# A change to a kernel

A Trainium2 kernel in Tile. Each change is traced through the code before it is run; then its result is given, and at the end why.

## The inputs

From the reference program:

~~~python
D_MODEL = 1024
BATCH = 1
SEQ = 512
DEPTH = 1
GRID_W = 64
CTX_LEN = 256
N_Q_HEADS = 8
N_KV_HEADS = 2
HEAD_DIM = 64
GROUP = N_Q_HEADS // N_KV_HEADS
ATTN_DIM = N_Q_HEADS * HEAD_DIM
KV_DIM = N_KV_HEADS * HEAD_DIM
CONV_DIM = D_MODEL - ATTN_DIM
MIX_DIM = ATTN_DIM + CONV_DIM
CONV_K = 3
OFF_K = ATTN_DIM
OFF_V = OFF_K + KV_DIM
OFF_B = OFF_V + KV_DIM
OFF_C = OFF_B + CONV_DIM
OFF_U = OFF_C + CONV_DIM
MIX_IN_DIM = OFF_U + CONV_DIM
D_FF = 2816
N_MOD = 9
ROPE_THETA = 10000.0
Q_BLOCK = 128
ATTN_SCALE = HEAD_DIM ** -0.5
EPS = 1e-6
D_MIX = D_MODEL
RET_HEADS = 4
RET_WIDTH = D_MIX // 2
RET_DK = RET_WIDTH // RET_HEADS
RET_DV = RET_WIDTH // RET_HEADS
GLA_HEADS = 4
GLA_WIDTH = D_MIX - RET_WIDTH
GLA_DV = GLA_WIDTH // GLA_HEADS
GLA_DK = GLA_DV // 2
GLA_RANK = 16
GLA_GATE_NORM = 16.0
CHUNK = 64
ROPE_BASE = 10000.0
N_KEYS = 128
N_EXPERTS = N_KEYS * N_KEYS
PEER_HEADS = 8
PEER_TOPK = 16
PEER_DQ = 256
PEER_BLOCK = 128
N_MOD_2 = 6
IN_COLS = sum(IN_SIZES)
def setup_inputs(seed=0):
    out = dict(first_inputs(seed))
    for name, value in second_inputs(seed + 1).items():
        if name != "x":
            out[name + "_2"] = value
    return out
def setup_inputs(seed=0):
    import zlib
    import numpy as np
    out = dict(_drawn_inputs(seed))
    spreads = {}
    factors = {'norm_ffn1': 4.836,
     'q_norm': 8.0,
     'k_norm': 8.0,
     'attn_out_norm': 3.888,
     'conv_out_norm': 3.896,
     'norm_ffn2': 5.283,
     'norm1_w_2': 5.11,
     'norm2_w_2': 4.561,
     'gla_gk_bias_f_2': 7.121,
     'gla_gk_bias_b_2': 7.716,
     'norm_f_w_2': 2.837}
    for name, (base, spread) in spreads.items():
        noise = np.random.default_rng([zlib.crc32(name.encode()), seed]).standard_normal(out[name].shape)
        drawn = base * np.exp(spread * noise) if base else spread * noise
        out[name] = __import__('jax').numpy.asarray(drawn.astype(out[name].dtype))
    for name, factor in factors.items():
        out[name] = (out[name] * factor).astype(out[name].dtype)
    return out
~~~

## The kernel

This version passes the check below. Parts that the changes do not touch are left out, as marked.

~~~python
from contextlib import ExitStack
from itertools import chain
import numpy as np
import concourse.bass as bass
import concourse.tile as tile
from concourse import mybir
F32 = mybir.dt.float32
F16 = mybir.dt.float16
U32 = mybir.dt.uint32
I32 = mybir.dt.int32
AF = mybir.ActivationFunctionType
ALU = mybir.AluOpType
AX = mybir.AxisListType.X
MUL, ADD, SUB = ALU.mult, ALU.add, ALU.subtract
P = 128
D = 1024
KT = 8
T = 512
NT = 4
TC = 256
DFF = 2816
NJ = 22
EPS = 1e-6
NEG = -3.0e38
WS = 64.0
AS = 0.125
US = 4.0
GS = 16.0
GW = 32768.0
EX = 32
NPRE, NRES, LEAD = 48, 2, 14
TAIL = 8
NSPM = 4
NUP, NROW = 8, 6
NTR, GF = 12, 42
PRE = (4, 2, 2)
# ... lines 37 to 43 stand in the diff
    i = np.arange(P)[None, :]
    f = np.float32
    c["ident"] = (i == j).astype(f)
    c["iota"] = np.broadcast_to(i, (P, P)).astype(f)
    c["le"] = (j <= i).astype(f)
    c["lemid"] = (j <= i).astype(f) - (j <= 63).astype(f)
    c["ge"] = (j >= i).astype(f)
    c["gemid"] = (j >= i).astype(f) - (j >= 64).astype(f)
    c["gt"] = (j > i).astype(f)
    c["lt"] = (j < i).astype(f)
    c["relf"] = np.maximum(i - j, 0).astype(f)
    c["relb"] = np.maximum(j - i, 0).astype(f)
    c["qdf"] = np.broadcast_to(i + 1, (P, P)).astype(f)
    c["qdb"] = np.broadcast_to(P - i, (P, P)).astype(f)
    c["kcol"] = np.concatenate([127 - j, j, 255 - j, 127 - j, j, 128 + j, 0 * j + 128, 0 * j], 1).astype(f)
    t = np.arange(T)
    row, col = (t // 64).astype(f), (t % 64).astype(f)
    def rope(nf):
        inv = (f(10000.0) ** (-np.arange(nf, dtype=f) / f(nf))).astype(f)
        ang = np.concatenate([row[:, None] * inv, col[:, None] * inv], 1).astype(f)
        return [a.reshape(NT, P, 2 * nf).transpose(1, 0, 2).reshape(P, -1).astype(f) for a in (np.cos(ang), np.sin(ang))]
    c["cos1"], c["sin1"] = rope(16)
    c["cos2"], c["sin2"] = rope(32)
    off, arrs, o = {}, [], 0
    for k, v in c.items():
        off[k] = (o, v.shape[1])
        o += v.shape[1]
        arrs.append(v)
    return np.ascontiguousarray(np.concatenate(arrs, 1)), off
class Stop(Exception):
    pass
class Rot:
    def __init__(self, items):
        self.items, self.i = items, 0
    def __call__(self):
        r = self.items[self.i % len(self.items)]
        self.i += 1
        return r
def shp(ap, shape):
    if len(shape) == 1:
        return ap
    names = "abcde"[:len(shape)]
    return ap.rearrange(f"p ({' '.join(names)}) -> p {' '.join(names)}", **dict(zip(names, shape)))
class Buf:
    def __init__(self, ap, off, n):
        self.ap, self.off, self.n = ap, off, n
    def f(self, *shape, at=0):
        n = int(np.prod(shape))
        assert at + n <= self.n
        return shp(self.ap[:, at:at + n], shape)
    def h(self, *shape, at=0):
        n = int(np.prod(shape))
        assert at % 2 == 0 and n % 2 == 0 and at + n <= 2 * self.n
        return shp(self.ap[:, at // 2:(at + n) // 2].bitcast(F16), shape)
    def u(self, *shape, at=0):
        n = int(np.prod(shape))
        return shp(self.ap[:, at:at + n].bitcast(U32), shape)
NARENA = 51900
def build(tc, A, cst, coff, out, stop=None, dbg=None):
    global _es
    nc = tc.nc
    es = _es = ExitStack()
    sb = es.enter_context(tc.tile_pool(name="sb", bufs=1))
    psp = es.enter_context(tc.tile_pool(name="psp", bufs=1, space=bass.MemoryType.PSUM))
    drp = es.enter_context(tc.tile_pool(name="drp", bufs=1, space=bass.MemoryType.DRAM))
    es.enter_context(tc.manual_schedule())
    es.enter_context(nc.allow_non_contiguous_dma(reason="strided weight tiles"))
    V, S, G, PE, SP = nc.vector, nc.scalar, nc.gpsimd, nc.tensor, nc.sync
    arena = sb.tile([P, NARENA], F32, name="arena")
    holes = [(0, NARENA)]
    def al(n, top=False):
        n = -(-n // 8) * 8
        for i in (range(len(holes) - 1, -1, -1) if top else range(len(holes))):
            o, m = holes[i]
            if m >= n:
                if top:
                    holes[i] = (o, m - n)
                    b = Buf(arena[:, o + m - n:o + m], o + m - n, n)
                else:
                    holes[i] = (o + n, m - n)
                    b = Buf(arena[:, o:o + n], o, n)
                if holes[i][1] == 0:
                    holes.pop(i)
                return b
        raise MemoryError(f"arena: {n} wanted, {holes}")
    def fr(*bs):
        for b in bs:
            holes.append((b.off, b.n))
        holes.sort()
        i = 0
        while i + 1 < len(holes):
            if holes[i][0] + holes[i][1] == holes[i + 1][0]:
                holes[i] = (holes[i][0], holes[i][1] + holes[i + 1][1])
                holes.pop(i + 1)
# ... lines 138 to 151 left out
    def mm(o, l, r, start=True, stop=True):
        PE.matmul(o, l, r, start=start, stop=stop)
    def tr(o, i):
        PE.transpose(o, i, (ident if i.dtype == F32 else ident16)[:i.shape[0], :i.shape[0]])
    def mm3(o, ws, xs, first=True, last=True):
        n = len(ws)
        for k in range(n):
            (wh, wl), (xh, xl) = ws[k], xs[k]
            mm(o, wh, xh, first and k == 0, False)
            mm(o, wh, xl, False, False)
            mm(o, wl, xh, False, last and k == n - 1)
# ... lines 163 to 191 left out
    def pump_load():
        while q_load and stg_free:
            key, fn = q_load.pop(0)
            staged[key] = stg_free.pop(0)
            fn(staged[key])
            q_split.append(key)
    def pump_raw():
        while q_raw and raw_free:
            key, fn = q_raw.pop(0)
            staged[key] = raw_free.pop(0)
# ... lines 202 to 204 left out
    def pump_start():
# ... lines 206 to 208 left out
        key = q_split.pop(0)
        b, s = staged.pop(key), spl_free.pop(0)
# ... lines 211 to 213 left out
        ops.extend((True, lambda c=c: act(hi[:, c], raw[:, c], scale=sc_)) for c in cs)
        ops.extend((False, lambda c=c: stt(lo[:, c], raw[:, c], sc_, hi[:, c], MUL, SUB)) for c in cs)
        def fin():
            ready[key] = s
            stg_free.append(b)
            pump_load()
        ops.append((False, fin))
    def pump_one():
        pump_start()
        if ops:
            ops.pop(0)[1]()
            if len(ops) == 1:
                ops.pop(0)[1]()
    def pump_hi():
        pump_start()
        while ops and ops[0][0]:
            ops.pop(0)[1]()
    def pump_lo():
        while ops:
            ops.pop(0)[1]()
    def pump_split(n=99):
        pump_start()
        while n > 0 and ops:
# ... lines 237 to 240 left out
    def need(key):
        while key not in ready:
# ... lines 243 to 249 left out
    def done_raw(key):
        raw_free.append(staged.pop(key))
        pump_raw()
    def done(key):
        spl_free.append(ready.pop(key))
    def ring(lst, n, size=2048):
        while len(lst) > n:
            fr(lst.pop())
        while len(lst) < n:
            lst.append(al(size))
    def wload(key, w, r0, nk, c0, ncol, scale=WS):
        src = w[r0:r0 + nk * P, c0:c0 + ncol].rearrange("(k p) c -> p k c", p=P)
        info[key] = (nk * ncol, scale)
        q_load.append((key, lambda b: SP.dma_start(b.f(nk, ncol), src)))
    def rload(key, eng):
        kind, c, h = key
        src = W["w_ada" if kind == "ada" else "w_mod_2"][512 * h:512 * h + 512, 512 * c:512 * c + 512]
        q_raw.append((key, lambda b: eng.dma_start(b.f(4, 512), src.rearrange("(k p) c -> p k c", p=P))))
# ... lines 268 to 338 left out
    def ssq(r_, src, first, e=None):
        if first:
            act(r_, src, AF.Square)
        else:
            t = tmp()[:, :src.shape[-1]]
            act(t, src, AF.Square)
            tt(r_, r_, t, ADD, e)
    def rstd(r_, n, bank):
        b = bank[:, :r_.shape[-1]]
        mm(b, ones, r_)
        act(r_, b, AF.Sqrt, bias=eps, scale=1.0 / n)
        V.reciprocal(r_, r_)
# ... lines 351 to 359 left out
    def modnorm_g(src, r_, mc, m, i_sh, j, hi, lo):
        late = None
        for k in range(KT):
            t = tmp()[:, :src.shape[-1]]
            add = m[:, 8 * i_sh + k, j:j + 1]
            stt(t, src[:, k], mcv[:, mc, k:k + 1], r_, MUL, MUL)
# ... lines 366 to 372 left out
        for _ in modnorm_g(*args):
# ... lines 374 to 377 left out
        for _ in range(n):
# ... lines 379 to 381 left out
        for _ in g:
            pass
    def norm_mod(src, N, bank, r_, g, m, i_sh, i_sc, j, dst, mc):
        for k in range(KT):
            ssq(r_, src[:, k, :], k == 0)
        rstd(r_, D, bank)
        coef(mc, g, m, i_sc, j)
        modnorm(src, r_, mc, m, i_sh, j, *dst)
# ... lines 390 to 414 left out
    def mods_half(key):
# ... lines 416 to 426 left out
        if h == 1:
            pend.append((kind, c, na))
# ... lines 429 to 437 left out
    def mhook():
        if pend:
            mods_fin(*pend.pop())
        if items and items[0] in staged:
            mods_half(items.pop(0))
# ... lines 443 to 446 left out
    for n, c in enumerate((0, 1, 3)):
        b, b2 = banks[2 * n], banks[2 * n + 1]
        for k in range(KT):
            mm(b[0:2], scv[:, k, 0:2], need_raw(("ada", c, k // 4)).f(4, 512)[:, k % 4], k == 0, k == KT - 1)
# ... lines 451 to 456 left out
        if n == 0:
            mods_fin(*pend.pop())
# ... lines 459 to 486 left out
    def kouter(jobs, mid=None):
        for k in range(KT):
            if k == 4 and mid:
                mid()
            for o, w, x in jobs:
                (wh, wl), (xh, xl) = w[k], x[k]
                mm(o, wh, xh, k == 0, False)
                mm(o, wh, xl, False, False)
                mm(o, wl, xh, False, k == KT - 1)
    def ffn(tag, ctx, hook, mid=None):
# ... lines 497 to 500 left out
        for ch in range(11):
# ... lines 502 to 507 left out
            for jj in range(2):
# ... lines 509 to 516 left out
                acts.append(al(N))
# ... lines 518 to 596 left out
    def mix_norm(cs):
        if cs is XC:
            while pend:
                mods_fin(*pend.pop())
# ... lines 601 to 605 left out
    if items[0][2]:
        mods_half(items.pop(0))
    while pend:
        mods_fin(*pend.pop())
    macc = [b_h.f(512), b_h.f(512, at=512)]
    ffn_out("f1o", acts, True, mcv[:, 2, :], mcv[:, 3, :], mhook, mix_norm)
    while len(items) > 16:
        mhook()
    ring(raw_free, 0)
    while pend:
        mods_fin(*pend.pop())
# ... lines 617 to 638 left out
    tbk, rbk, gbk = Rot(banks[0:4]), Rot(banks[4:6]), Rot([banks[2], banks[3], banks[0], banks[1]])
# ... lines 640 to 647 left out
    def ssum(x, n, r_):
        t = b_t1.f(n, 64)
        act(t, x, AF.Square)
        V.tensor_reduce(r_, t, axis=AX, op=ADD)
    def hstat(r_):
        act(r_, r_, AF.Sqrt, bias=eps, scale=1.0 / 64)
        V.reciprocal(r_, r_)
    def hscale(x, n, r_, i):
        tt(x, x, r_.unsqueeze(2).to_broadcast([P, n, 64]), MUL)
        tt(x, x, gq(i, n), MUL)
    def rope1(x, tiles, g):
# ... lines 659 to 661 left out
        cb, sb_ = (t_[:, tiles[0]:tiles[-1] + 1].unsqueeze(2).to_broadcast([P, *sh]) for t_ in (cos1, sin1))
# ... lines 663 to 742 left out
    def gemms():
        for kind, ch in (("c", 5), ("u", 7), ("c", 6), ("u", 8), ("b", 3), ("b", 4)):
            w = need(("mix", ch))
            for q in range(2):
                b, w_, x_ = gbk(), wk(w, KT, 256, P * q), hk(hx)
# ... lines 748 to 767 left out
        b, r_ = gbk(), rst[:, 0:512]
        mm(b, ones, r_)
# ... lines 770 to 772 left out
        act(r_, b, AF.Sqrt, bias=eps, scale=1.0 / 512)
# ... lines 774 to 779 left out
        for k in range(4):
            t = tmp()
            stt(t, scn[:, k, :], col("conv_out", k), r_, MUL, MUL)
# ... lines 783 to 787 left out
        for n in range(KT):
            b, w = gbk(), wk(need(("mixo", 1, n // 4)), 4, 512, P * (n % 4))
# ... lines 790 to 806 left out
    def scores(a, h):
# ... lines 808 to 810 left out
        for j in range(2):
            for i in range(2):
                mm(s_[j][:, 0:384], q, kT[:, g, i, 384 * j:384 * j + 384], i == 0, i == 1)
# ... lines 814 to 832 left out
    def pv(a, h, pt):
        o = obk[:, 64 * h:64 * h + 64]
        g = h // 4
        for st in range(6):
            mm(o, pt[:, st, 0], vv[:, st, g, 0], st == 0, False)
            mm(o, pt[:, st, 0], vv[:, st, g, 1], False, False)
            mm(o, pt[:, st, 1], vv[:, st, g, 0], False, st == 5)
# ... lines 840 to 874 left out
    gbk.items[:] = [banks[7]]
    sc_, ex, pt_ = [], [], []
    for i in range(8 * NT + 3):
        if i < 8 * NT:
            sc_.append(scores(i // 8, i % 8))
        if sc_ and i:
            ex.append(expo(*sc_.pop(0)))
        if ex and i > 1:
            pt_.append(ptrans(*ex.pop(0)))
# ... lines 884 to 888 left out
        if pt_ and i > 2:
            pv(*pt_.pop(0))
        step(qh)
        pump_one()
# ... lines 893 to 948 left out
        for k, _ in enumerate(modnorm_g(cT, rst[:, XC], 1, m23, 0, 1, *hc)):
# ... lines 950 to 961 left out
    while items:
        mhook()
    while pend:
        mods_fin(*pend.pop())
# ... lines 966 to 1029 left out
    def stat2(cs):
        r_ = r12[:, cs]
        stt(r_, rst[:, cs], EPS, r_, MUL, ADD)
        mm(banks[7][:, 0:256], ones, r_)
        act(r_, banks[7][:, 0:256], AF.Sqrt, bias=eps2, scale=1.0 / D)
        V.reciprocal(r_, r_)
# ... lines 1036 to 1038 left out
    ffn_out("f2o", acts, False, mcv[:, 2, :], None, lambda: jobs and jobs.pop(0)(), norm2x, more, stat2)
# ... lines 1040 to 1059 left out
    def tokproj(name, h, tiles, evac, pump=True):
        ws = units_of(name)
        for a in tiles:
# ... lines 1063 to 1066 left out
            for _ in range(NP1 if pump else 0):
                pump_one()
# ... lines 1069 to 1071 left out
    def rope2(x_, a):
        x1, x2 = (x_[:, a].rearrange("p (h t f) -> p h t f", h=4, t=2)[:, :, i] for i in range(2))
        fa, fb, fo = (t_.f(4, 64) for t_ in b_ro)
        cb, sn = (t_[:, a:a + 1].to_broadcast([P, 4, 64]) for t_ in (cos2, sin2))
# ... lines 1076 to 1096 left out
    for a, _ in enumerate(tokproj("rk", hx, range(NT), to_act(rk, IW * RKS))):
# ... lines 1098 to 1110 left out
    for a, _ in enumerate(tokproj("rv", hx, range(NT), to_act(rv))):
# ... lines 1112 to 1115 left out
        else:
            d = a - 2
            b = sb_()
            for h in range(4):
                for i in range(2):
                    mm(b[:, P * h:P * h + P], b_kd[2 * d + i].f(4, P)[:, h], rvc[:, i, P * h:P * h + P], i == 0, i == 1)
# ... lines 1122 to 1130 left out
    def ret_states():
        for i in range(3):
            kds = []
            for d in range(2):
                c = i if d == 0 else 3 - i
                kds.append(kdr().f(4, P))
                tt(kds[d], hv(rk[:, c]), dk(d, d), MUL)
            yield
            for d in range(2):
                c = i if d == 0 else 3 - i
                b = sb_()
                for h in range(4):
                    mm(b[:, P * h:P * h + P], kds[d][:, h], rv[:, c, P * h:P * h + P])
# ... lines 1144 to 1149 left out
    for a, _ in enumerate(tokproj("rq", hx, range(NT), to_act(rq))):
# ... lines 1151 to 1157 left out
    for a, _ in enumerate(tokproj("rg", hx, range(NT), to_act(rg, IW, AF.Silu))):
# ... lines 1159 to 1180 left out
    act(L6[:, :, 0:64].rearrange("p a (two x) -> p a two x", two=2)[:, :, :, 0:16],
        b[:, 0:192].rearrange("p (a two x) -> p a two x", a=6, two=2), scale=IW)
# ... lines 1183 to 1193 left out
    for i in range(6):
        b = lbk()
        mm(b, LT[i // 4][:, P * (i % 4):P * (i % 4) + P], GU)
# ... lines 1197 to 1216 left out
    def ret_scores(c):
        b = sb_()
        for h in range(4):
            mm(b[:, P * h:P * h + P], kT[:, h, P * c:P * c + P], qT[:, h, P * c:P * c + P])
# ... lines 1221 to 1225 left out
    def ret_out(c):
        At, qd = b_A[c % 2].f(4, P), [b_.f(4, P) for b_ in b_qd]
        o = banks[7]
        for h in range(4):
            oh = o[:, P * h:P * h + P]
            mm(oh, At[:, h], rv[:, c, P * h:P * h + P], True, False)
            mm(oh, qd[0][:, h], SR(0, c)[:, h], False, False)
            mm(oh, qd[1][:, h], SR(1, c)[:, h], False, True)
# ... lines 1234 to 1258 left out
    for _ in tokproj("gk", hx, range(NT), to_act(gk)):
# ... lines 1260 to 1280 left out
    def gla_ctx_k():
        for d in range(2):
            e = sb_()
            for a in range(2):
                two = a == d
                mm(e[:, 256 * a:256 * a + 256], T_gt if d == 0 else T_lt, lac[:, a, 256 * d:256 * d + 256], True, not two)
                if two:
                    mm(e[:, 256 * a:256 * a + 256], ones, lac[:, 1 - a, 256 * d:256 * d + 256], False, True)
            act(b_kd[d].f(512), e, AF.Exp, scale=1.0 / 16)
            tt(b_kd[d].f(512), b_kd[d].f(512), b_gkc.f(512), MUL)
    def gla_ctx_s():
        for d in range(2):
            kd, b = b_kd[d].f(2, 256), sb_()
            for p in range(2):
                for a in range(2):
                    mm(b[:, 256 * p:256 * p + 256], kd[:, a, P * p:P * p + P], gvc[:, a, 256 * p:256 * p + 256], a == 0, a == 1)
# ... lines 1297 to 1304 left out
    def gla_sums():
        b = tb()
        for c in range(NT):
            for d in range(2):
                for p in range(2):
                    q = 8 * d + 2 * c + p
                    mm(b[:, q:q + 1], la[:, c, 256 * d + P * p:256 * d + P * p + P], ones[:, 0:1])
        act(b_ds.f(16), b[:, 0:16], AF.Exp, scale=1.0 / 16)
    def gla_states():
        for i in range(3):
            for d in range(2):
                c = i if d == 0 else 3 - i
                b, kd = sb_(), b_kd[d].f(256)
                mm(b[:, 0:256], T_gt if d == 0 else T_lt, la[:, c, 256 * d:256 * d + 256])
# ... lines 1319 to 1321 left out
            for d in range(2):
                c = i if d == 0 else 3 - i
                u, kd = sb_(), b_kd[d].f(256)
                for p in range(2):
                    mm(u[:, 256 * p:256 * p + 256], kd[:, P * p:P * p + P], gv[:, c, 256 * p:256 * p + 256])
# ... lines 1327 to 1336 left out
    for i, _ in enumerate(tokproj("gv", hc, range(2), to_act(gvc))):
        gk_T(i)
    drain(rc)
    for i, _ in enumerate(tokproj("gv", hx, range(NT), to_act(gv))):
# ... lines 1341 to 1352 left out
    for _ in tokproj("gg", hx, range(NT), to_act(gg, IW, AF.Silu)):
# ... lines 1354 to 1365 left out
    def gla_keys(c):
        cs = slice(P * c, P * c + P)
        km, qm = b_km[c % 2].f(2, 2, 2, P), b_qm[c % 2].f(2, 2, 2, P)
        for d in range(2):
            b = tb()
            for p in range(2):
                mm(b[:, 256 * p:256 * p + 256], la[:, c, 256 * d + P * p:256 * d + P * p + P], T_f if d == 0 else T_b)
            bv = b.rearrange("p (q k i) -> p q k i", q=2, k=2)
            act(X[d], bv, AF.Exp, scale=1.0 / 16)
            act(Xk[d], bv[:, :, 0, :], AF.Exp, scale=-1.0 / 16)
            tt(qm[:, d], gqT[:, :, cs].unsqueeze(2).to_broadcast([P, 2, 2, P]), X[d], MUL)
            for a in range(2):
                hp = slice(64 * a, 64 * a + 64)
                tt(km[hp, d, :, a], gkT[hp, :, cs], Xk[d][hp], MUL, G)
    def gla_scores(c):
        Am, km, qm = b_A[c % 2].f(2, 4, P), b_km[c % 2].f(2, 2, 2, P), b_qm[c % 2].f(2, 2, 2, P)
        for d in range(2):
            b = sb_()
            for p in range(2):
                for a in range(2):
                    mm(b[:, 256 * p + P * a:256 * p + P * a + P], km[:, d, p, a], qm[:, d, p, 0])
            mask = (T_le if d == 0 else T_ge).bitcast(U32).unsqueeze(1).to_broadcast([P, 4, P])
            V.copy_predicated(Am[:, d], mask, hv(b))
    def gla_out(c):
        Am, qm = b_A[c % 2].f(2, 4, P), b_qm[c % 2].f(2, 2, 2, P)
        o = banks[7]
        for p in range(2):
            op = o[:, 256 * p:256 * p + 256]
            mm(op, qm[:, 0, p, 1], SG(0, c)[:, p], True, False)
            mm(op, qm[:, 1, p, 1], SG(1, c)[:, p], False, False)
            for a in range(2):
                h = 2 * p + a
                mm(o[:, P * h:P * h + P], Am[:, 0, h], gv[:, c, P * h:P * h + P], False, False)
                mm(o[:, P * h:P * h + P], Am[:, 1, h], gv[:, c, P * h:P * h + P], False, a == 1)
        head_out(c, o, gg, b_e[c % 2])
    def gla_chunks():
        for c0 in (0, 2):
            gla_keys(c0)
            gla_keys(c0 + 1)
            yield
            if c0:
                head_T(1, b_e[1], yg)
            gla_scores(c0)
            yield
            gla_scores(c0 + 1)
            gla_out(c0)
            yield
            gla_out(c0 + 1)
            yield
            head_T(c0, b_e[0], yg)
        head_T(3, b_e[1], yg)
    tsc(mcv[:, 2, :], m23[:, 16:24, 0], IW, MUL)
    gc_ = gla_chunks()
    step(gc_)
    for n in range(KT):
        w = wk(need(("wout", n // 2)), KT, 256, P * (n % 2))
        b = pb()
        mm3(b, w[0:4], hk(yr))
        stt(xT[:, n], b, mcv[:, 2, n:n + 1], xT[:, n], MUL, ADD)
        step(gc_)
        for _ in range(WP1):
            pump_one()
    drain(gc_)
    checkpoint("yg", yg[0])
    fr(*b_A, *b_km, *b_qm, *b_e, b_yr, b_gv, b_gg, b_la, b_gqT, b_gkT, *b_X, *bSG.values(), b_T, b_gu, b_lg)
    coef(0, "norm2", m23, 4, 0)
    b_kk, b_ks = al(2 * 1024), al(2 * 1024)
    kkT, ks = b_kk.f(2, 8, P), b_ks.f(2, 8, P)
    for i, nm_ in enumerate(("peer_k1_2", "peer_k2_2")):
        SP.dma_start(ks[:, i], W4[nm_].rearrange("h n d -> n h d"))
    wbk = Rot([banks[i] for i in (0, 1, 2, 5, 6)])
    def wout(n, cs):
        w = wk(need(("wout", n // 2)), KT, 256, P * (n % 2))
        b = wbk()[:, 0:256]
        mm3(b, w[4:8], hk(yg, cs))
        stt(xT[:, n, cs], b, mcv[:, 2, n:n + 1], xT[:, n, cs], MUL, ADD)
        ssq(rst[:, cs], xT[:, n, cs], n == 0, G)
    def keys_T(i, hh):
        b = tb()
        for h in range(4):
            tr(b[:, P * h:P * h + P], ks[:, i, 4 * hh + h])
# ... lines 1447 to 1452 stand in the diff
    for n in range(KT):
        wout(n, XB)
        if n % 2:
            done(("wout", n // 2))
        if n == 2:
            rstd(rst[:, XA], D, banks[7])
            na = modnorm_x(XA, 0, m23, 3, 0)
        if na:
            step(na, 2)
        for _ in range(WP2):
            pump_one()
    drain(na)
    fr(b_yg)
    checkpoint("x5", b_x.f(4096))
    fr(b_ks)
    hxk = hk(hx)
    tsc(mcv[:, 2, :], m23[:, 40:48, 0], 1.0 / (US * GS), MUL)
    g2c = mcv[:, 2, :]
    T0, ND, NB = P + EX, T - P - EX, (T - P - EX) // 32
    NE, GE = P, 8
    NGR = NE // GE
    ring(spl_free, max(0, 2 - len(ready)))
    b_DT = [al(1024) for _ in range(2)]
    b_dn = [al(1024) for _ in range(2)]
    sscr = drp.tile([NPRE - NRES, P, ND], F32, name="sscr")
    b_sp = [al(ND) for _ in range(3)]
    sg, se, trb = {}, [0, 0, 0, 0], []
    Xd = [(h_[:, T0:], l_[:, T0:]) for h_, l_ in hxk]
    trp = Rot(banks[0:2])
    sbk = Rot(banks[2:4])
    lo_pe = [False]
    def dn_load():
        e = se[0]
        if e < NE:
            SP.dma_start(b_dn[e % 2].f(D), W["peer_down_2"][P * e:P * e + P, :])
            se[0] += 1
    def s_tr():
        e = se[1]
        se[1] += 1
        if e >= NE:
            s_act()
            return
        dn, dt_ = b_dn[e % 2].f(D), b_DT[e % 2]
        dh, dl = dt_.h(KT, P), dt_.h(KT, P, at=1024)
        for i in range(2):
            b = trp()
            for k in range(4):
                d_ = dn[:, P * (4 * i + k):P * (4 * i + k) + P]
                PE.matmul(b[:, P * k:P * k + P], d_, ident, start=k == 0, stop=k == 3, is_transpose=True)
            bv = b.rearrange("p (k e) -> p k e", k=4)
            if i == 0:
                s_act()
            act(dh[:, 4 * i:4 * i + 4], bv, scale=WS)
            trb.append((lo_pe[0], dl[:, 4 * i:4 * i + 4], b, bv, dh[:, 4 * i:4 * i + 4]))
        dn_load()
    def s_lo():
        while trb:
            pe, dl, b, bv, dh = trb.pop(0)
            if pe:
                PE.matmul(b, negi, dh.rearrange("p k e -> p (k e)"), start=False, stop=True, skip_group_check=True)
                act(dl, bv, scale=WS)
            else:
                stt(dl, bv, WS, dh, MUL, SUB)
    def s_mm(half):
        e = se[2]
        dt_ = b_DT[e % 2]
        dh, dl = dt_.h(KT, P), dt_.h(KT, P, at=1024)
        if half == 0:
            sb_now[0] = sbk()
        b, ks_ = sb_now[0], range(4 * half, 4 * half + 4)
        mm3(b[:, 0:ND], [(dh[:, k], dl[:, k]) for k in ks_], [Xd[k] for k in ks_], half == 0, half == 1)
        if half == 0:
            return
        se[2] += 1
        s_pend.append((e, b))
    def s_act():
        while s_pend:
            e, b = s_pend.pop(0)
            if NRES <= e < NPRE:
                o = b_sp[e % 3].f(ND)
# ... lines 1533 to 1542 left out
    def sp(n=1):
        for _ in range(n):
            if se[2] < NPRE:
                pieces[se[3] % 4]()
                se[3] += 1
    for _ in range(2):
        dn_load()
    NV = NT * 8 * 2 * 16
    b_V, b_I, b_TS, b_PO = al(NV), al(NV), al(NV // 2), al(NV // 2)
    Vt, It = b_V.f(NT, 8, 32), b_I.u(NT, 8, 32)
    TS, PO = b_TS.f(NT, 8, 16), b_PO.u(NT, 8, 16)
    b_s = [al(512) for _ in range(4)]
    b_cd = [al(2 * 56) for _ in range(4)]
    b_q = [al(1024)]
    sr, cr = Rot(b_s), Rot(b_cd)
    def top16(two):
        for half in range(2):
            c_ = slice(8 * half, 8 * half + 8)
            for v, i, x in two:
                V.max(v[:, c_], x)
            yield
            for v, i, x in two:
                V.max_index(i[:, c_], v[:, c_], x)
            yield
            if half == 0:
                for v, i, x in two:
                    V.match_replace(x, v[:, c_], x, NEG)
                yield
    ROWS = ((0, 1, 16, 0), (1, 1, 8, 16), (2, 2, 5, 24), (4, 4, 3, 34), (8, 8, 1, 46))
    def first(h, a0, sv):
        for a in range(2):
            yield from top16([(Vt[:, a0 + a, h, 16 * i:16 * i + 16], It[:, a0 + a, h, 16 * i:16 * i + 16], sv[:, a, i])
                              for i in range(2)])
        cd = cr().f(2, 56)
        for a in range(2):
            for r0, nr, nc_, o in ROWS:
                v1, v2 = Vt[:, a0 + a, h, r0:r0 + nr], Vt[:, a0 + a, h, 16:16 + nc_]
                tt(cd[:, a, o:o + nr * nc_].rearrange("p (r c) -> p r c", r=nr), v1.unsqueeze(2).to_broadcast([P, nr, nc_]),
                   v2.unsqueeze(1).to_broadcast([P, nr, nc_]), ADD, G)
        bgq.insert(min(1, len(bgq)), top16([(TS[:, a0 + a, h], PO[:, a0 + a, h], cd[:, a, 0:54]) for a in range(2)]))
    bgq = []
    def bg(n):
        while n and bgq:
            g_ = bgq[0]
            if next(g_, 1):
                bgq.remove(g_)
            else:
                n -= 1
    gbk = Rot(banks[4:8])
    def finish_h():
        rstd(rst[:, XB], D, banks[7])
        drain(modnorm_x(XB, 0, m23, 3, 0))
    for h in range(8):
        w = need(("wq", h))
        qs = b_q[0].f(2, T)
        bs, ws = [gbk(), gbk()], [wk(w, KT, 256, P * i) for i in range(2)]
        if h == 0:
            for cs in (XA, XB):
                kouter([(bs[i][:, cs], ws[i], hk(hx, cs)) for i in range(2)], finish_h if cs is XA else None)
        else:
            mm3(bs[0], ws[0], hxk)
        act(qs[:, 0], bs[0], scale=IW)
        if h == 0:
            s_tr()
            s_lo()
        sp()
        bg(6)
        pump_one()
        if h:
            mm3(bs[1], ws[1], hxk)
        act(qs[:, 1], bs[1], scale=IW)
        done(("wq", h))
        sp()
        bg(6)
        pump_one()
        sp()
        bg(6)
        pump_one()
        for aa in range(2):
            b = gbk()
            bv = b.rearrange("p (a i n) -> p a i n", a=2, i=2)
            for a in range(2):
                for i in range(2):
                    mm(bv[:, a, i], qs[:, i, P * (2 * aa + a):P * (2 * aa + a) + P], kkT[:, i, h])
            sv = sr().f(2, 2, P)
            act(sv, bv)
# ... lines 1629 to 1634 stand in the diff
    checkpoint("h2", hx[0])
    lo_pe[0] = True
    fr(*b_s, *b_cd, *b_q, b_kk)
    ring(stg_free, 0)
    ring(spl_free, 0)
    ring(stg_free, 3, 1024)
    ring(spl_free, 2, 1024)
    for gr in range(NGR):
        for c in range(4):
            for i in range(2):
                wload(("up", gr, c, i), W["peer_up_2"], 1024 * gr + 512 * i, 4, 256 * c, 256, scale=US)
    sp(PRE[0])
    pump_load()
    b_g, b_i, b_if = al(NT * P), al(NT * P), al(NV // 2)
    gw, i12, If = b_g.f(NT, 16, 8), b_i.h(2, NT, P), b_if.h(NT, 2, 16, 8)
    b_mx, b_pf, b_ij, b_i4 = al(NT * 8), [al(256) for _ in range(4)], al(1024), al(256)
    mx = b_mx.f(NT * 8)
    ts_ = b_TS.f(NT * 8, 16)
    pos, pa, pb_, pt_ = (b.h(NT * P) for b in b_pf)
    iotaj, iota4 = b_ij.h(16, P), b_i4.h(P, 4)
    G.tensor_copy(iotaj, iota[:, 0:16].unsqueeze(2).to_broadcast([P, 16, P]))
    G.tensor_copy(iota4, iota.unsqueeze(2).to_broadcast([P, P, 4]))
    V.tensor_copy(pos.rearrange("p (a k h) -> p a k h", a=NT, k=16), PO.rearrange("p a h k -> p a k h"))
    V.tensor_copy(mx, ts_[:, :, 0])
    tt(ts_, ts_, mx.unsqueeze(2).to_broadcast([P, NT * 8, 16]), SUB)
    act(ts_, ts_, AF.Exp)
    sp(PRE[1])
    for a in range(NT):
        V.tensor_copy(If[:, a], It[:, a].rearrange("p h (i j) -> p i j h", i=2))
    sp(PRE[1])
    tsc(pa, pos, 16.0, ALU.is_ge)
    for n, thr in enumerate((24.0, 29.0, 34.0, 37.0, 40.0, 43.0)):
        stt(pa, pos, thr, pa, ALU.is_ge, ADD)
        sp(n % 2)
    tsc(pt_, pos, -45.0, ADD, 0.0, ALU.max)
    tt(pa, pa, pt_, ADD)
    tsc(pb_, pa, 16.0, MUL)
    for m_, c_ in ((8.0, 8.0), (5.0, 14.0), (3.0, 22.0), (1.0, 38.0)):
        tsc(pt_, pa, m_, MUL, c_, ADD)
        tt(pb_, pb_, pt_, ALU.min)
    sp(PRE[1])
    tt(pb_, pos, pb_, SUB)
    V.tensor_reduce(mx, ts_, axis=AX, op=ADD)
    V.reciprocal(mx, mx)
    for a in range(NT):
        tt(gw[:, a], TS[:, a].rearrange("p h k -> p k h"), b_mx.f(NT, 8)[:, a:a + 1].to_broadcast([P, 16, 8]), MUL)
    sp(PRE[1])
    fr(b_V, b_I, b_TS, b_PO, b_mx)
    b_eq, b_ix, b_hk = al(1024), al(P + EX), [al(4 * 64) for _ in range(2)]
    eq = b_eq.h(16, P)
    ix = [b_ix.ap[:, 0:P].bitcast(I32), b_ix.ap[:, P:P + EX].bitcast(I32)]
    ix1 = tmps[2][:, 0:P].bitcast(I32)
    def decode(a):
        for i, ps_ in enumerate((pa, pb_)):
            x_ = ps_[:, P * a:P * a + P].unsqueeze(1)
            tt(eq, iotaj, x_.to_broadcast([P, 16, P]), ALU.is_equal)
            sp(PRE[2])
            eq4 = b_eq.h(16, 16, 8)
            tt(eq4, eq4, If[:, a, i].unsqueeze(2).to_broadcast([P, 16, 16, 8]), MUL)
            for n in (8, 4, 2):
                tt(eq[:, 0:n], eq[:, 0:n], eq[:, n:2 * n], ADD)
            sp(PRE[2])
            tt(i12[:, i, a], eq[:, 0], eq[:, 1], ADD)
        if a < 2:
            t = tmps[a][:, 0:P]
            stt(t, i12[:, 0, a], 128.0, i12[:, 1, a], MUL, ADD)
            V.tensor_copy(ix[0] if a == 0 else ix1, t)
        if a:
            hk_ = b_hk[a % 2].h(4, P)
            b = gbk()
            b16 = b.bitcast(F16)
            for i in range(2):
                tr(b16[:, P * i:P * i + P], i12[:, 1 - i, a])
            tr(b[:, 256:256 + P], gw[:, a].rearrange("p k h -> p (k h)"))
            act(hk_[:, 0:2], b16[:, 0:256].rearrange("p (i t) -> p i t", i=2))
            act(hk_[:, 2], b[:, 256:256 + P], scale=GW)
            stt(hk_[:, 3], b[:, 256:256 + P], GW, hk_[:, 2], MUL, SUB)
    gscr = drp.tile([NB, P, P, 32], F32, name="gscr")
# ... lines 1713 to 1719 stand in the diff
        if q == 7:
            SP.dma_start(gscr[nb], Gs)
    def gates_flush():
        while gpend:
            gates_out(*gpend.pop(0))
    def gates(a, hook):
        hk_ = b_hk[a % 2].h(4, P)
        for q0_ in range(EX // 4 if a == 1 else 0, 32, 2):
            two = []
            bc = lambda q, i: hk_[:, i:i + 2, 4 * q:4 * q + 4].unsqueeze(2).to_broadcast([P, 2, P, 4])
            for q in (q0_, q0_ + 1):
                b_ = ohr()
                oh, gh = b_.h(2, P, 4), b_.h(2, P, 4, at=8 * P)
                tt(oh, iota4.unsqueeze(1).to_broadcast([P, 2, P, 4]), bc(q, 0), ALU.is_equal)
                two.append((q, oh, gh))
# ... lines 1735 to 1748 stand in the diff
    ac = [b_ac.f(P), b_ac.f(EX, at=P)]
    def spread():
        for s_ in range(NS):
            o = slice(EX * s_, EX * s_ + EX)
            S.dma_start(ix[1][o], ix1[0:EX, o])
            S.dma_start(b_gx.f(EX)[o], gw[0:EX, 1].rearrange("p k h -> p (k h)")[:, o])
    def acc_init(g_):
        for q in range(2):
            b = gbk()
            for k in range(4):
                for i in range(2):
                    x_ = hx[i][:, 4 * q + k, 0:P] if g_ == 0 else hx1.h(2, KT, P)[:, i, 4 * q + k]
                    mm(b[:, P * k:P * k + P], x_, ident16, i == 0, i == 1)
            copy(b_acc[g_].f(D)[:, 512 * q:512 * q + 512], b)
    def gen_fetch():
        jobs_ = [(u, g_, j) for u in range(2) for g_ in range(2) for j in range((P, EX)[g_])]
        todo, held = list(jobs_), {}
        for u, g_, j in jobs_:
            while todo and b_row:
                job = todo.pop(0)
                held[job] = b_row.pop(0)
                G.indirect_dma_start(out=held[job].f(D), out_offset=None,
                                     in_=W["peer_up_2" if job[0] else "peer_down_2"],
                                     in_offset=bass.IndirectOffsetOnAxis(ap=ix[job[1]][:, job[2]:job[2] + 1], axis=0))
            b_ = held.pop((u, g_, j))
            row, acc, c_ = b_.f(D), b_acc[g_].f(D), ac[g_]
            if u == 0:
                V.scalar_tensor_tensor(row, row, 1.0, acc, op0=MUL, op1=MUL, accum_out=c_[:, j:j + 1])
            elif j == 0:
                act(c_, c_, AF.Gelu)
                tt(c_, c_, gw[:, 0].rearrange("p k h -> p (k h)") if g_ == 0 else b_gx.f(EX), MUL)
                tsc(acc, row, c_[:, 0:1], MUL)
            else:
                stt(acc, row, c_[:, j:j + 1], acc, MUL, ADD)
            b_row.append(b_)
            yield
    b_fo = al(EX)
    fold = b_fo.f(EX)
    V.tensor_reduce(fold, ident.rearrange("p (s t) -> p t s", t=EX), axis=AX, op=ADD)
    fetch = gen_fetch()
    nf = [0]
    def fetch_to(n):
        while nf[0] < n:
            step(fetch)
            nf[0] += 1
    gcnt = [0]
    def ghook():
        gcnt[0] += 1
        sp(2 if gcnt[0] % 8 else 3)
        pump_lo()
        if 4 < gcnt[0] < GF:
            fetch_to(nf[0] + 1)
        if gcnt[0] % 3 == 0:
            pump_hi()
    decode(0)
    acc_init(0)
# ... lines 1805 to 1811 stand in the diff
    acc_init(1)
    fr(hx1)
    for a in (2, 3):
        decode(a)
        if a == 3:
# ... lines 1817 to 1823 stand in the diff
    b_Gt = [al(4 * ND) for _ in range(2)]
    wt = {}
    def load_gates(gr, hf):
        if gr < NGR:
            SP.dma_start(b_Gt[hf].f(NB, 4, 32),
                         gscr[:, :, GE * gr + 4 * hf:GE * gr + 4 * hf + 4, :].rearrange("b p i t -> p b i t"))
    def s_back(e):
        if NRES <= e < NPRE and e not in sg:
            sg[e] = al(ND, top=True)
            SP.dma_start(sg[e].f(ND), sscr[e - NRES])
    def w_hi(e):
        if e >= NE:
            return
        if e not in sg:
            s_act()
        s_back(e)
        s_back(e + GE)
        gt = b_Gt[e // 4 % 2].f(NB, 4, 32)[:, :, e % 4, :]
        t = tmp()[:, 0:ND]
        stt(t.rearrange("p (b t) -> p b t", t=32), sg[e].f(NB, 32), GS, gt, MUL, MUL)
        wt[e] = (sg[e].h(ND), sg[e].h(ND, at=ND))
        act(wt[e][0], t)
        wlo.append((wt[e][1], t, wt[e][0]))
        if e % 4 == 3:
            load_gates(e // GE + 1, e // 4 % 2)
    wlo = []
    def w_lo():
        if wlo:
            tt(*wlo.pop(0), SUB)
    for n in range(NTR):
        sp()
        pump_lo()
        if n % 3 == 1:
            pump_hi()
    load_gates(0, 0)
    for e in range(GE):
        s_back(e)
    load_gates(0, 1)
    w_hi(0)
    for e in range(1, GE):
        w_hi(e)
        w_lo()
        sp(1)
        pump_split(1)
    w_lo()
    lo_pe[0] = False
    while se[2] < NPRE:
        sp()
    n0, ntot = nf[0], 2 * (P + EX)
    nst = NGR * KT
    wts = [1 if st < NPRE - GE - LEAD or st > NE - GE - LEAD else 3.4 for st in range(nst - TAIL)] + [0] * TAIL
    plan = [n0 + round((ntot - n0) * sum(wts[:st + 1]) / sum(wts)) for st in range(nst)]
    tbanks = [(banks[2 * i], banks[2 * i + 1]) for i in (0, 0, 1, 2)]
    def tail_k(k, cs):
        x_ = xT[:, k, cs]
        ssq(rst[:, cs], x_, k == 0)
        act(x_, x_, scale=col("norm_f", k))
    def tail_T(k, a):
        tr(tbanks[a][k // 4][:, P * (k % 4):P * (k % 4) + P], xT[:, k, P * a:P * a + P])
    def tail_out(tiles):
        b, rs_ = gbk(), rst[:, 512:516]
        for a in tiles:
            mm(b[:, a:a + 1], rst[:, P * a:P * a + P], ones[:, 0:1])
        rs_ = rs_[:, tiles[0]:tiles[-1] + 1]
        act(rs_, b[:, tiles[0]:tiles[-1] + 1], AF.Sqrt, bias=eps, scale=1.0 / D)
        V.reciprocal(rs_, rs_)
        for n, a in enumerate(tiles):
            for i in range(2):
                o, s_ = b_ot[a].f(2, 512)[:, i], rs_[:, n:n + 1]
                if i:
                    act(o, tbanks[a][i], scale=s_)
                else:
                    tsc(o, tbanks[a][i], s_, MUL)
                (S if i else SP).dma_start(out[0, P * a:P * a + P, 512 * i:512 * i + 512], o)
    def tail_fetched():
        act(rst[:, 520:521], eps, AF.Sqrt)
        r_, late = rst[:, 0:T0], None
        for k in range(KT):
            b = banks[k % 4]
            x_, t = xT[:, k, 0:T0], r_ if k == 0 else tmp()[:, 0:T0]
            tr(b[:, 0:P], b_acc[0].f(D)[:, P * k:P * k + P])
            mm(b[:, P:T0], b_acc[1].f(D)[:, P * k:P * k + P], fold)
            stt(x_, b[:, 0:T0], m23[:, 40 + k, 0:1], x_, MUL, ADD)
            if late is not None:
                tt(r_, r_, late, ADD)
# ... lines 1909 to 1913 left out
        tt(r_, r_, late, ADD)
# ... lines 1915 to 1920 left out
    for gr in range(NGR):
        if gr == NGR - 1:
            gbk = Rot(banks[6:8])
            b_ot = [al(D) for _ in range(NT)]
            tf = tail_fetched()
        for k in range(KT):
# ... lines 1927 to 1929 left out
            b = gbk()
            ws = []
            for e in range(GE):
                u = us[e // 4]
                ws.append([u.h(4, 256, at=at)[:, e % 4, P * (k % 2):P * (k % 2) + P] for at in (0, 1024)])
# ... lines 1935 to 1946 left out
            stt(xT[:, k, T0:], b[:, 0:ND], g2c[:, k:k + 1], xT[:, k, T0:], MUL, ADD)
# ... lines 1948 to 1957 left out
            if gr == NGR - 1:
                tail_k(k, slice(T0, T))
# ... lines 1960 to 1966 left out
        fr(*[sg.pop(GE * gr + e) for e in range(GE)])
# ... lines 1968 to 1993 left out
~~~

## The check

Each version is built for the chip and then run in the instruction-level simulator with its race detector on. The run must end, and the outputs must be finite and agree with the reference within bounds. A version can fail by a data race, a semaphore race, a deadlock, NaN or inf, wrong values, a read of memory that it has not written, or a refusal by the build. The simulator fills memory that was never written with NaN and refuses most reads of bytes that still belong to an earlier tile. Tile gives a tile its slot at its first write; tiles of one tag take their slots in the order in which the code first writes them, while other ready work may be reordered; a deadlock over slots is found when the kernel is built.

## Change 1, to the kernel above

~~~diff
--- before.py
+++ after.py
@@ -37,7 +37,8 @@
 MH, CH = 5, 4
 PB = (7,)
 FX, NP1, NP2 = 3, 2, 1
-WP1, WP2 = 2, 1
+WP1, WP2, WP3 = 2, 1, 0
+EARLY = False
 def constants():
     c = {}
     j = np.arange(P)[:, None]
@@ -1447,6 +1448,8 @@
         copy(kkT[:, i, 4 * hh:4 * hh + 4], b.rearrange("p (h n) -> p h n", h=4))
     for n in range(KT):
         wout(n, XA)
+        for _ in range(WP3):
+            pump_one()
         if n % 2:
             keys_T(n // 4, n // 2 % 2)
     na = None
@@ -1629,6 +1632,7 @@
             bgq.append(first(h, 2 * aa, sv))
             bg(6)
             pump_one()
+    lo_pe[0] = EARLY
     while bgq:
         sp()
         bg(4)
@@ -1713,7 +1717,7 @@
     b_Gs = [al(4096) for _ in range(2)]
     b_oh = [al(2 * 4 * P) for _ in range(4)]
     ohr = Rot(b_oh)
-    gpend = []
+    gpend, gmm = [], []
     def gates_out(b, nb, q):
         Gs = b_Gs[nb % 2].f(P, 32)
         act(Gs[:, :, 4 * q:4 * q + 4], b.rearrange("p (t i) -> p i t", t=4), scale=1.0 / GW)
@@ -1735,14 +1739,17 @@
             for q, oh, gh in two:
                 tt(gh, oh[:, 1:2].to_broadcast([P, 2, P, 4]), bc(q, 2), MUL)
             gates_flush()
-            for q, oh, gh in two:
-                b = gbk()
-                for r_ in range(4):
-                    for i in range(2):
-                        mm(b[:, P * r_:P * r_ + P], oh[:, 0, :, r_], gh[:, i, :, r_], i == 0, i == 1)
-                t_ = P * a + 4 * q - T0
-                gpend.append((b, t_ // 32, t_ % 32 // 4))
+            gates_mm()
+            gmm.extend((P * a + 4 * q - T0, oh, gh) for q, oh, gh in two)
             hook()
+    def gates_mm():
+        while gmm:
+            t_, oh, gh = gmm.pop(0)
+            b = gbk()
+            for r_ in range(4):
+                for i in range(2):
+                    mm(b[:, P * r_:P * r_ + P], oh[:, 0, :, r_], gh[:, i, :, r_], i == 0, i == 1)
+            gpend.append((b, t_ // 32, t_ % 32 // 4))
     NS = P // EX
     b_acc, b_ac, b_gx = [al(D), al(D)], al(P + EX), al(EX)
     b_row = [al(D) for _ in range(3)]
@@ -1805,7 +1812,6 @@
     decode(1)
     spread()
     gates(1, ghook)
-    gates_flush()
     hx1 = al(1024)
     for i in range(2):
         V.tensor_copy(hx1.h(2, KT, NS, EX)[:, i], hx[i][:, :, P:T0].unsqueeze(2).to_broadcast([P, KT, NS, EX]))
@@ -1817,7 +1823,10 @@
             fr(b_i, b_eq, b_if, b_ij, *b_pf)
             ring(spl_free, 8 - len(ready), 1024)
         gates(a, ghook)
-        gates_flush()
+    gates_flush()
+    gates_mm()
+    sp()
+    gates_flush()
     fr(*b_Gs, *b_oh, *b_hk, b_i4)
     ring(spl_free, NUP - len(ready), 1024)
     b_row.extend(al(D) for _ in range(NROW - 3))
~~~

### Trace

1. Hunks, in the diff's order.
 - Constants: `WP3 = 0` and `EARLY = False` are added; the other constants stay.
 - `wout(n, XA)` loop: `for _ in range(WP3): pump_one()`.
 - `lo_pe[0] = EARLY` is placed before `while bgq`.
 - `gpend, gmm = [], []`: one more Python list.
 - `gates`: the matmuls of a pair move from their own trip to the next, through the new `gates_mm`. Touched: the four `b_oh` buffers, `gbk` banks 4 to 7, and `b_Gs`.
 - The `gates_flush()` after `gates(1, ghook)` goes.
 - The `gates_flush()` after each `gates(a, ghook)` for a = 2, 3 goes. A tail of flush, mm, `sp()`, flush follows the loop.

2. `WP3`: `range(0)` gives no trip, so nothing changes. `EARLY`: the list is built as `lo_pe = [False]` and no printed line changes it before the new store. After the `bgq` loop `lo_pe[0] = True` still runs. Both hunks are inert.

3. Trips of `gates(1)`. `range(EX // 4, 32, 2)` is 8, 10, ..., 30, so twelve trips.
 - Trip 1 (q = 8, 9): flush empty, mm empty, `gmm` receives t_ = 128 + 32 - 160 = 0 and 4.
 - Trip 2 (q = 10, 11): flush empty, mm issues q = 8, 9 and fills `gpend`, `gmm` receives 8 and 12.
 - Trip 3: flush evacuates q = 8, 9, then mm issues q = 10, 11.
 - Trip 12 (q = 30, 31): flush evacuates q = 26, 27, mm issues q = 28, 29, `gmm` keeps q = 30, 31.
 On leaving, `gpend` holds two unread banks, and `gmm` holds two pairs.

4. Are the one-hot buffers overwritten before the delayed matmul reads them? `ohr` turns over four buffers, two a trip. Trip n writes slots 0, 1; trip n+1 writes slots 2, 3 and then calls `gates_mm()` for slots 0, 1; trip n+2 writes 0, 1 again. The reads precede the rewrite in the code, and Tile draws the write-after-read wait. The stored `oh, gh` are views, not closures over the changing `b_`. Across `gates(1)` to `gates(2)` the rotation continues, so the same alternation holds. This closes at `gates_mm()` standing ahead of `gmm.extend`.

5. Late-bound names: `t_` is computed at the extend with the current `a`, and `gates_mm` unpacks `(t_, oh, gh)`. `hk_` is read only by the `tt` calls of the same trip. The last entry has t_ = 384 + 124 - 160 = 348, giving nb = 10 and q = 7; `NB` is 352 // 32 = 11. Indices close.

6. Banks within one call. `gbk` is `Rot(banks[4:8])`. A trip flushes two banks and then takes the next two, so at most two are pending. No collision arises inside a call: `ghook` runs `sp`, the pump and the fetch. The printed `s_tr` takes `trp` (banks 0, 1), `s_mm` takes `sbk` (banks 2, 3), and `gen_fetch` takes none.

7. Does anything call `gbk()` between the end of `gates(1)` and the next flush? Let q = 28 sit in bank X and q = 29 in bank X+1, modulo the four.
 - `acc_init(1)`: `for q in range(2): b = gbk()` takes X+2 and X+3, each copied out at once.
 - `decode(2)`: `if a:` is true, and `b = gbk()` is the third call, so it takes X+4, which is X again.
 Bank X still holds the gate product of q = 28. The formerly present `gates_flush()` would have read it. The first flush now comes in the first trip of `gates(2)`, after `decode(2)` is complete. The collision is real.

8. What lands in bank X. `tr(b16[:, P * i:P * i + P], i12[:, 1 - i, a])` for i = 0, 1 writes 256 fp16 elements, which are fp32 columns 0 to 127. `tr(b[:, 256:256 + P], ...)` writes columns 256 to 383. These PE transposes overwrite, as the Trainium skill's PSUM page says of the 2-byte form; unit step, even length and a start on a 4-byte boundary place each element at its own address. So block r_ = 0 and block r_ = 2 of q = 28 are lost. Is this a race? PE writes, the `act` reads into `hk_`, and the later `act` in `gates_out` are tracked accesses of one bank that Tile orders. The order is definite and wrong, so no race follows.

9. What the late flush reads. `gates_out(b, 2, 4)` (t_ = 80: 80 // 32 = 2, 80 % 32 // 4 = 4) reads bank X as fp32. Columns 0 to 127 are pairs of fp16 integers from 0 to 127, read as one word each. An fp16 index of 64 is 0x5400; as the upper half of an fp32 word that is about 2.2e12. An index of 32 (0x5000) gives about 8.6e9, and 127 (0x57F0) about 5e14. Scaled by `1.0 / GW` (1/32768), these are roughly 2.6e5, 6.7e7 and 1.6e10. They go to `Gs`, then to `gscr`, as the gates of token T0 + 80 = 240.

10. Do those values stay finite? `w_hi` forms `t = sg * GS * gt` with GS = 16, then `act(wt[e][0], t)` writes it to `sg[e].h(ND)`, an fp16 view with a maximum of 65504. With gt between 6.7e7 and 1.6e10, a stored score of only 1e-4 is enough to pass that bound. The score evacuation is in lines left out; ordinary activations over 128 keys and 128 experts will contain many larger than that. The fp16 high part becomes inf, and `w_lo` computes t - inf = -inf. The products of inf and -inf with the up weights sum to inf or NaN in PSUM, and the `stt` into `xT[:, k, T0:]` carries that to token 240 of the output.

11. The next boundary, for completeness. After `gates(2)` two banks X', X'+1 are pending and `decode(3)` takes only X'+2. The first trip of `gates(3)` flushes X', X'+1 before taking X'+3 and X'. That one is clean. The buffers freed at a = 3 (`b_i, b_eq, b_if, b_ij, *b_pf`) are not operands of the pending matmuls; `b_oh` and `b_Gs` stay until after the tail.

12. The tail: flush reads the previous pair, `gates_mm` issues the last pair, `sp()` uses other banks, and the last flush writes q = 7 of nb = 10 and starts its DMA before `fr(*b_Gs, ...)`. It closes.

13. Forecast: the one fault is certain on every schedule. `decode(2)` reuses the bank that `gpend` still owes to `gates_out`, because `acc_init(1)` plus `decode(2)` make three `gbk()` calls with two banks pending. Index bits read as fp32 are large enough to overflow the fp16 weights, so inf and then NaN is likelier than finite wrong values.

Verdict before the run: it produces NaN or inf (chance of passing: 3 in 100).

### Result

The version produced NaN or inf.

~~~text
NonfiniteError: arena_65 has 81 nonfinite elements, 0.1797762784090909%
~~~

## Trying a fix

Step 7 found this fault. 81 / 0.001797762784 gives 45056 elements, which is 128 by `ND` = 352, the shape of one fp16 `wt` half. That fits step 10, with `arena_65` likely such a view. `gpend` must be emptied before `acc_init(1)` and `decode(2)` turn `gbk` over.

~~~diff
--- before.py
+++ after.py
@@ -1813,4 +1813,5 @@
     spread()
     gates(1, ghook)
+    gates_flush()
     hx1 = al(1024)
     for i in range(2):
~~~

The flush reads q = 28, 29 before the three `gbk()` calls, so bank X is free when `decode(2)` takes it. The pairs q = 30, 31 stay in `gmm`, whose operands lie in `b_oh`, and the first trip of `gates(2)` issues them. The delay survives, and no space is added. After `gates(2)` only one bank is taken while two are pending. The left-out lines and the extra `sp()` in the tail are the remaining risk. Chance of passing: 93 in 100.

The patched version passed the check.

The run confirms that the one restored `gates_flush()` cures the fault, with the delayed matmuls kept; the patched version was not run on a chip. It gives up the delayed evacuation of q = 28 and 29 past `acc_init(1)`. The cause says "must be emptied before `acc_init(1)`", but its two calls take the other two banks, so a flush just before `decode(2)` would also do. That place was not run.

## Why change 1 failed

A result in a bank handed round by a `Rot` of four must be read, in the code's order, before the first write to the bank that the fourth later call gives out. The rule comes from the code: `gbk` hands out banks without knowing what `gpend` still owes. Before the change, the `gates_flush()` after `gates(1, ghook)` protected these lines. The overwrite follows the code order, which the TensorE queue keeps between the matmuls and the transposes and which Tile's waits keep for the late read, so a chip would compute from the same corrupted gates.

The trace in hindsight. The forecast was right. Step 7 decided it, by counting three `gbk()` calls against two pending banks; steps 8 and 9 gave the columns and magnitudes. Recounted: twelve trips, t_ = 80 with nb = 2 and q = 4, 2.2e12 / 32768 = 6.7e7, and 1e-4 × 16 × 6.7e7 is about 1.07e5, above 65504. Step 10 rested on score sizes in left-out lines; the nonfinite result fits overflow there but names no instruction, and it does not show whether `xT` was reached. Step 11's boundary after `gates(2)` recounts as clean, and the patched version, which has no flush there, passed.

To carry over. When a change defers the evacuation of PSUM results, count every call on the same bank rotation between the last matmul and the delayed read, including calls in other helpers, against the banks still pending.
